# A change to a kernel

A Trainium2 kernel in raw Bass. Each change is traced through the code before it is run; then its result is given, and at the end why.

## The inputs

From the reference program:

~~~python
D_MODEL = 1024
BATCH = 1
SEQ = 256
DEPTH = 1
GRID_W = 64
MEM_LEN = 256
HG_HEADS = 8
HG_DIM = 128
HG_WIDTH = HG_HEADS * HG_DIM
HG_CHUNK = 64
NA_HEADS = 8
NA_DIM = 64
NA_WIDTH = NA_HEADS * NA_DIM
NA_KH = 8
NA_KW = 16
CA_HEADS = 4
CA_DIM = 128
CA_WIDTH = CA_HEADS * CA_DIM
N_BRANCH = 3
D_FF = 2816
CONV_W = 3
EPS = 1e-6
F_FLOOR = 1e-12
MASK_NEG = -1e30
IN_SIZES = (HG_WIDTH,) * 5 + (NA_WIDTH,) * 3 + (CA_WIDTH,) + (D_MODEL,) * N_BRANCH
IN_COLS = sum(IN_SIZES)
DEPTH_2 = 2
N_MIXERS = 2
N_RWKV_LAYERS = (DEPTH_2 + 1) // 2
N_GMLP_LAYERS = DEPTH_2 // 2
N_MEM = 256
RWKV_HEAD = 64
RWKV_HEADS = D_MODEL // RWKV_HEAD
LORA_DECAY = 64
LORA_AAA = 64
LORA_GATE = 160
GN_EPS = 64e-5
GMLP_CHUNK = 128
GMLP_WIDTH = 2 * D_MODEL
GMLP_GROUP_DIM = 128
GMLP_GROUPS = GMLP_WIDTH // GMLP_GROUP_DIM
XATTN_HEADS = 4
XATTN_HEAD_DIM = D_MODEL // XATTN_HEADS
RMS_EPS = 1e-6
_drawn_inputs = setup_inputs
def setup_inputs(seed=0):
    out = dict(first_inputs(seed))
    for name, value in second_inputs(seed + 1).items():
        if name != "x":
            out[name + "_2"] = value
    return out
def setup_inputs(seed=0):
    import zlib
    import numpy as np
    out = dict(_drawn_inputs(seed))
    spreads = {}
    factors = {'norm_mix': 3.487,
     'hg_gnorm': 4.847,
     'na_rpb': 3.557,
     'mem_norm': 8.0,
     'conv_b': 5.129,
     'mem_norm_2': 6.436,
     'xattn_norm_2': 8.0,
     'rwkv_w1_2': 4.467,
     'rwkv_w2_2': 4.595,
     'rwkv_k_k_2': 3.447,
     'rwkv_ln_b_2': 8.0,
     'gmlp_v_norm_2': 6.969,
     'ffn2_norm_2': 3.661,
     'gmlp_b_s_2': 2.883}
    for name, (base, spread) in spreads.items():
        noise = np.random.default_rng([zlib.crc32(name.encode()), seed]).standard_normal(out[name].shape)
        drawn = base * np.exp(spread * noise) if base else spread * noise
        out[name] = __import__('jax').numpy.asarray(drawn.astype(out[name].dtype))
    for name, factor in factors.items():
        out[name] = (out[name] * factor).astype(out[name].dtype)
    return out
~~~

## The kernel

This version passes the check below. Parts that the changes do not touch are left out, as marked.

~~~python
from contextlib import ExitStack
import numpy as np
import concourse.bass as bass
from concourse import mybir
F32 = mybir.dt.float32
F32R = mybir.dt.float32r
I32 = mybir.dt.int32
ALU = mybir.AluOpType
ACT = mybir.ActivationFunctionType
AX = mybir.AxisListType.X
P = 128
D = 1024
# ... lines 13 to 15 left out
FF = 2816
FIT = FF // 256
# ... lines 18 to 32 left out
BANKS = 4
# ... lines 34 to 88 left out
consts_in ones_in params_in first_in x_in mem_in mem_rest mem_root mem2_in bias_in bias_rest rows_in out_done piece_done high_done low_done op_high op_low u_evac
# ... lines 90 to 97 left out
rw_std rw_out fin_gain fin_log fin_inv fin_log2 fin_logs fin_std gm_vnorm gm_vstd gm_vout0 gm_vout1 gm_mask gm_mix gm_mixed gm_root gm_up
# ... lines 99 to 126 left out
def build(nc, a):
    ctx = ExitStack()
    with ctx:
        def sb(name, shape):
            return ctx.enter_context(nc.sbuf_tensor(name, shape, F32))
        t = Bag()
        def both(name, pages=1):
# ... lines 134 to 148 left out
        t.wl = [ctx.enter_context(nc.sbuf_tensor(f"wl{i}", [P, 1024], F32R)) for i in range(PIECE_SLOTS)]
        t.pages, t.page_r = both("pages", N_PAGES)
        t.page = [t.pages[:, i * FP:(i + 1) * FP] for i in range(N_PAGES)]
        t.const = sb("const", [P, N_CONST])
        t.param = sb("param", [P, N_PARAM + 2 * KT])
        t.rstd = sb("rstd", [P, T])
        t.stat = sb("stat", [P, 48])
        t.lb = sb("lb", [P, 48])
        t.pc = sb("pc", [P, KT * NCH])
        t.centre = sb("centre", [P, P])
        t.zrow = ctx.enter_context(nc.sbuf_tensor("zrow", [P, P], mybir.dt.bfloat16))
        t.ps = ctx.enter_context(nc.psum_tensor("ps", [P, 8, 512], F32))
        s = {n: ctx.enter_context(nc.semaphore(n)) for n in SEM_NAMES}
        s["raw_in"] = [ctx.enter_context(nc.semaphore(f"raw_in{i}")) for i in range(RAW_SLOTS)]
        block = ctx.enter_context(nc.Block())
        @block.sync
        def _(sp):
            load_program(sp, a, t, s)
        @block.tensor
        def _(pe):
            tensor_program(pe, t, s)
        @block.scalar
        def _(act):
            scalar_program(act, a, t, s)
        @block.vector
        def _(dve):
            vector_program(dve, t, s)
        @block.gpsimd
        def _(pool):
            pool_program(pool, t, s)
def cst(t, name, rows=P):
    return t.const[0:rows, CCOL[name]:CCOL[name] + 128]
def folded(t, name):
    return t.const[:, CCOL[name]:CCOL[name] + CH]
def par(t, name, i=0, n=1):
    c = PCOL[name] + i
    return t.param[:, c:c + n]
def tiles(ap, n=KT):
    return ap.rearrange("p (n t) -> p n t", n=n)
def load_program(sp, a, t, s):
    def load(n, slot, first=False):
        if not first:
            sp.wait_ge(s["low_done"], n * 2 - 2)
        src = a.stream[n] if isinstance(n, int) else a.stream[bass.ds(n, 1)].rearrange("a p n -> p (a n)")
        sp.dma_start(t.raw[slot][:], src).then_inc(s["raw_in"][slot], 16)
    half = FP // 2
    sp.dma_start(t.page[0][:, 0:half], a.mem_t[:, 0:half]).then_inc(s["mem_in"], 16)
    sp.dma_start(t.param[:, 0:N_PARAM], a.params).then_inc(s["params_in"], 16)
    sp.dma_start(t.raw[0][:, 0:half], a.stream[0][:, 0:half]).then_inc(s["first_in"], 16)
    sp.dma_start(t.page[0][:, half:FP], a.mem_t[:, half:FP]).then_inc(s["mem_rest"], 16)
    sp.dma_start(t.raw[0][:, half:FP], a.stream[0][:, half:FP]).then_inc(s["raw_in"][0], 16)
    sp.dma_start(t.const[:, 0:P], a.consts[:, 0:P]).then_inc(s["ones_in"], 16)
    load(1, 1, first=True)
    sp.dma_start(t.x[:], a.x_t).then_inc(s["x_in"], 16)
    sp.dma_start(t.const[:, P:N_CONST], a.consts[:, P:N_CONST]).then_inc(s["consts_in"], 16)
    def bias(n):
        row, h = n // NA_H, n % NA_H
        part = slice(NA_COLS * (1 - row % 2), NA_COLS * (2 - row % 2))
        dst = t.page[14 + row // 2][part, :].rearrange("p (h r c) -> p h r c", h=NA_H, r=4)
        sp.dma_start(dst[:, h], a.bias_window(h, row)).then_inc(s["bias_rest" if row // 2 else "bias_in"], 16)
    windows = T // NA_COLS * NA_H
    for k in range(windows // 2):
        load(RAW_SLOTS + k, k % RAW_SLOTS)
        for n in range(4 * (k - 4), min(4 * (k - 3), windows)) if k >= 4 else ():
            bias(n)
    rounds = N_BLK // RAW_SLOTS
    with sp.Fori(1 + windows // 2 // RAW_SLOTS, rounds) as i:
        for k in range(RAW_SLOTS):
            load(i * RAW_SLOTS + k, k)
    for n in range(rounds * RAW_SLOTS, N_BLK):
        load(n, n % RAW_SLOTS)
    for q in range(4):
        c = slice(q * 512, (q + 1) * 512)
        sp.wait_ge(s["norm_out"], KT * (len(PLAIN) - 1) + 2 * q + 2)
        sp.dma_start(a.out[:, c], t.h[:, c]).then_inc(s["out_done"], 16)
def tensor_program(pe, t, s):
    ps = t.ps
    def split_mm(out, w, act, start, stop, weights_move=False):
        for q, (x, y) in enumerate(((0, 0), (0, 1), (1, 0))):
# ... lines 228 to 233 stand in the diff
        return t.wh[i], t.wl[i]
    def bank_free(n):
        if not isinstance(n, int) or n >= BANKS:
            pe.wait_ge(s["u_evac"], n - (BANKS - 1))
    def up_piece(n, bank, b, hf, act, name=None, at_=None):
        if hf == 0:
            bank_free(n)
        w = piece(b, hf) if at_ is None else piece(*at_)
        for kk in range(4):
            k = 4 * hf + kk
            operand_part(name, k)
            for j in range(2):
                cols = slice(kk * 256 + j * P, kk * 256 + (j + 1) * P)
                mm = split_mm(ps[:, bank, j * T:(j + 1) * T], [x[:, cols] for x in w],
                              [x[:, k * T:(k + 1) * T] for x in act],
                              start=hf == 0 and j == 0 and kk == 0, stop=k == KT - 1)
        mm.then_inc(s["piece_done"], 1)
    def token_piece(n, bank, b, hf, act, name=None):
        if hf == 0:
            bank_free(n)
        w = piece(b, hf)
        for kk in range(4):
            k = 4 * hf + kk
            operand_part(name, k)
            for tb in range(TB):
                mm = split_mm(ps[:, bank, tb * 256:(tb + 1) * 256], [x[:, kk * 256:(kk + 1) * 256] for x in w],
                              [x[:, k * T + tb * P:k * T + (tb + 1) * P] for x in act],
                              start=hf == 0 and tb == 0 and kk == 0, stop=k == KT - 1, weights_move=True)
        mm.then_inc(s["piece_done"], 1)
    def up_block(n, bank, b, act, name=None, between=lambda: None):
        for hf in range(2):
            if hf:
                between()
            up_piece(n, bank, b, hf, act, name)
    def wide_block(n, bank, b, name=None, between=lambda: None):
        bank_free(n + 1)
        for hf in range(2):
            if hf:
                between()
            wh, wl = piece(b, hf)
            for run in ((0, 1), (2, 3)) if name and hf else (range(4),):
                for part in range(2):
                    for kk in run:
                        k = 4 * hf + kk
                        if part == 0:
                            operand_part(name, k)
                        for j in range(2):
                            cols = slice(kk * 256 + j * P, kk * 256 + (j + 1) * P)
                            if part == 0:
                                mm = pe.matmul(ps[:, bank + j, :], wh[:, cols], t.norm_r[:, 2 * k * T:2 * (k + 1) * T],
                                               start=k == 0, stop=False, skip_group_check=True)
                            else:
                                mm = pe.matmul(ps[:, bank + j, T:2 * T], wl[:, cols], t.sq_r[:, k * T:(k + 1) * T],
                                               start=False, stop=k == KT - 1, skip_group_check=True)
            mm.then_inc(s["piece_done"], 1)
    def token_block(n, bank, b, act, name=None):
        for hf in range(2):
            token_piece(n, bank, b, hf, act, name)
    def half_project(seg, act, first, count=2):
        for n in range(first, first + count):
            bank_free(SEG[seg] + n)
            w = piece(BLK[seg] + n // 2, n % 2)
            for j in range(2):
                for k in range(4):
                    mm = split_mm(ps[:, (SEG[seg] + n) % BANKS, j * T:(j + 1) * T],
                                  [x[:, k * 256 + j * P:k * 256 + (j + 1) * P] for x in w],
                                  [x[:, k * T:(k + 1) * T] for x in act], start=j == 0 and k == 0, stop=k == 3)
            mm.then_inc(s["piece_done"], 1)
    def project(seg, act, first=0, n=4, groups=1, token=False, name=None):
        n0, b0 = SEG[seg] + first, BLK[seg] + first
        body = token_block if token else up_block
        if groups > 1:
            with pe.Fori(0, groups) as i:
                for k in range(n):
                    body(i * n + (n0 + k), (n0 + k) % BANKS, At(i * n + (b0 + k), b0 + k), act)
            return
        for k in range(n):
            body(n0 + k, (n0 + k) % BANKS, b0 + k, act, None if k else name)
    def operand_part(name, k):
        if name and k % 2 == 0:
            pe.wait_ge(s["op_low"], 4 * OPERAND[name] + (k // 2 + 1))
    def operand(name):
        pe.wait_ge(s["op_low"], 4 * (OPERAND[name] + 1))
    def norm_sum(name):
        parts, bank = norm_partial(t, name), 6 if name == "mem2" else 4
        pe.wait_ge(s["norm_part"], 2 * NORM[name] + 2)
        pe.matmul(ps[:, bank, 0:T], cst(t, "ones"), parts[:, 0:T], start=True, stop=True).then_inc(s["norm_sum"], 1)
    def first_norm_sum(name):
        pe.wait_ge(s["fin_gain"], 3)
        pe.wait_ge(s["norm_sq"], 2 * NORM[name] + 2)
        for k in range(KT):
            mm = pe.matmul(ps[:, 5, 0:T], t.page[3][:, k * P:(k + 1) * P], t.page[12][:, k * T:(k + 1) * T],
                           start=k == 0, stop=k == KT - 1)
        mm.then_inc(s["fin_gain"], 1)
    norm_parts = (t.sq_r, t.h_r)
    def ffn(f, seg, name):
        n, b = SEG[seg], BLK[seg]
        def down(step, blk, buf):
            pe.wait_ge(s["hidden_ready"], step + (f * FIT + 1))
            hid = hidden_parts(t, buf)
            for k in range(2):
                w = piece(blk, k)
                for j in range(KT):
                    mm = split_mm(ps[:, 4 + j // 2, (j % 2) * T:(j % 2 + 1) * T], [x[:, j * P:(j + 1) * P] for x in w],
                                  [x[:, k * T:(k + 1) * T] for x in hid], start=False, stop=False)
                mm.then_inc(s["piece_done"], 1)
        def sums():
            norm_sum(name)
        up_block(n, n % BANKS, b, norm_parts, name)
        up_block(n + 1, (n + 1) % BANKS, b + 1, norm_parts, between=sums)
        pe.wait_ge(s["norm_var"], NORM[name] + 1)
        pe.wait_ge(s["zero_row"], 1)
        for bank in range(4, 8):
            pe.matmul(ps[:, bank, 0:1], t.zrow[:, :], t.zrow[:, 0:1], start=True, stop=True,
                      skip_group_check=True)
        trips = (FIT - 1) // 2
        with pe.Fori(0, trips - 1) as i:
            for k in range(2):
                r = b + 2 + 3 * k
                for j in range(2):
                    m = n + 2 + 2 * k + j
                    up_block(i * 4 + m, m % BANKS, At(i * 6 + (r + j), r + j), norm_parts)
                down(i * 2 + k, At(i * 6 + (r + 2), r + 2), k)
        r = b + 2 + 6 * (trips - 1)
        for j in range(4):
            m = n + 2 + j + 4 * (trips - 1)
            up_block(m, m % BANKS, r + j, norm_parts)
# ... lines 361 to 366 stand in the diff
            for k in range(2):
                mm = split_mm(ps[:, 4 + j // 2, (j % 2) * T:(j % 2 + 1) * T], [x[:, j * P:(j + 1) * P] for x in parts[k]],
                              [x[:, k * T:(k + 1) * T] for x in hid], start=False, stop=False)
            if j % 2:
                mm.then_inc(s["acc_done"], 1)
        pe.wait_ge(s["acc_done"], 4 * (f + 1))
        pe.sem_inc(s["piece_done"], 2)
    def swiglu(f, seg, name):
        n, b = SEG[seg], BLK[seg]
        def sums():
            if f == 1:
                norm_sum("mem2")
            norm_sum(name)
            if f == 1:
                first_norm_sum(name)
        for st in range(FIT):
            wide_block(n + 4 * st, n % BANKS, b + 2 * st, None if st else name)
            wide_block(n + 4 * st + 2, (n + 2) % BANKS, b + 2 * st + 1, between=(lambda: None) if st else sums)
        def down_part(w, entries):
            for low_part in range(2):
                for e in entries:
                    jj, k = divmod(e, HT)
                    for j in range(2):
                        cols, bank = slice(e % 4 * 256 + j * P, e % 4 * 256 + (j + 1) * P), down_bank(jj) + j
                        hid = hidden_tile(t, f, k)
                        if low_part:
                            mm = pe.matmul(ps[:, bank, T:2 * T], w[1][:, cols], hid[:, 0:T], start=False,
                                           stop=k == HT - 1, skip_group_check=True)
                        else:
                            mm = pe.matmul(ps[:, bank, :], w[0][:, cols], hid, start=k == 0, stop=False,
                                           skip_group_check=True)
            return mm
        pe.wait_ge(s["norm_var"], NORM[name] + 1)
        for p in range(HT):
            w = piece(b + 2 * FIT + p // 2, p % 2)
            if p == 0:
                pe.wait_ge(s["hidden_ready"], f * FIT + FIT - 2)
            if p == 4:
                pe.wait_ge(s["hidden_ready"], (f + 1) * FIT)
            quarter = 4 * p // HT
            if 4 * p % HT == 0 and quarter >= 2:
                pe.wait_ge(s["x_up"], 4 * f + quarter - 1)
            cut = (4 * p + 3) // HT * HT
            if 4 * p < cut:
                down_part(w, range(4 * p, cut))
                if cut // HT >= 2:
                    pe.wait_ge(s["x_up"], 4 * f + cut // HT - 1)
                mm = down_part(w, range(cut, 4 * p + 4))
            else:
                mm = down_part(w, range(4 * p, 4 * p + 4))
            mm.then_inc(s["piece_done"], 1)
    def attention(head, between, ahead):
        def scores(heads):
            made = [(g, head(g)) for g in heads]
            for g, a in made:
                if a.ready:
                    pe.wait_ge(s["u_evac"], a.ready)
            if heads[0] >= 2:
                pe.wait_ge(s["att_exp"], heads[-1] - 1)
            for qb in range(TB):
                for g, a in made:
                    mm = pe.matmul(ps[:, 4 + g % 2, qb * 256:(qb + 1) * 256], a.q[:, qb * P:(qb + 1) * P], a.k,
                                   start=True, stop=True)
            mm.then_inc(s["att_scores"], len(heads))
        def turn(g):
            pe.wait_ge(s["att_prob"], g + 1)
            if g >= 1:
                pe.wait_ge(s["att_turned_sb"], g)
            for qb in range(TB):
                for mb in range(TB):
                    mm = pe.transpose(ps[:, 6, mb * 256 + qb * P:mb * 256 + (qb + 1) * P],
                                      att_buf(t, g)[:, qb * 256 + mb * P:qb * 256 + (mb + 1) * P], cst(t, "ident"))
            mm.then_inc(s["att_turned"], 1)
        def mix(heads):
            made = [(g, head(g)) for g in heads]
            for g, a in made:
                if a.mix_ready:
                    pe.wait_ge(s["u_evac"], a.mix_ready)
            pe.wait_ge(s["att_turned_sb"], heads[-1] + 1)
            if heads[0] >= 1:
                pe.wait_ge(s["att_low"], heads[0])
            for mb in range(TB):
                for g, a in made:
                    mm = pe.matmul(ps[a.rows, 7, 0:T], a.v(mb), att_turned(t, g)[:, mb * T:(mb + 1) * T],
                                   start=mb == 0, stop=mb == TB - 1, skip_group_check=True)
# ... lines 452 to 494 left out
    for b in range(TB):
        pe.matmul(ps[:, 5, b:b + 1], norm_partial(t, "mem")[:, b * P:(b + 1) * P], cst(t, "ones")[:, 0:1],
                  start=b == 0, stop=True, skip_group_check=True)
# ... lines 498 to 505 left out
    project("w_in", norm_parts, n=16, name="mix0")
    def value_blocks(first_scores):
        project("w_in", norm_parts, first=16, n=1, token=True)
        first_scores()
        project("w_in", norm_parts, first=17, n=1, token=True)
    def projection_piece(k):
        at_ = WOVEN + k // 2
        n = SEG["w_in"] + at_
        (token_piece if 20 <= at_ < 24 else up_piece)(n, n % BANKS, BLK["w_in"] + at_, k % 2, norm_parts)
    attention(branch_head, projection_piece, value_blocks)
    def branch_project(m):
        half_project("na_o", (t.work_r[:, 0:half], t.work_r[:, half:FP]), 2 * m)
    def scores_free(i):
        if i < 4:
            if i == 3:
                pe.wait_ge(s["att_low"], NA_H + CA_H)
            return
        last = i - 4 if i < 16 else 2 * i - 19
        if last < 4:
            pe.wait_ge(s["hg_taken"], last + 1)
        else:
            pe.wait_ge(s["hg_kept"], last - 3)
    def step_scores(i):
        level, hh = HG_STEPS[i]
        keys, queries = hg_buf(t, i)
        if level == "same":
            pe.wait_ge(s["hg_ksum"], 1)
            pe.wait_ge(s["u_evac"], SEG["w_in"] + 12)
            keys, queries = (t.page[n][:, hh * 1024:(hh + 1) * 1024] for n in (2, 0))
        else:
            pe.wait_ge(s["hg_gh"], i - 1)
        scores_free(i)
        for j in range(8):
            at_ = j // 2 * T + j % 2 * P
            if level == 128:
                other = j // 2 * T + (1 - j % 2) * P
                mm = pe.matmul(ps[:, hg_bank(i) + j // 4, (j % 4) * P:(j % 4 + 1) * P], keys[:, at_:at_ + P],
                               queries[:, other:other + P], start=True, stop=True)
                continue
            for par in range(2):
                k_, q_ = at_ + par * CH, at_ + (1 - par if level == CH else par) * CH
                mm = pe.matmul(ps[par * CH:(par + 1) * CH, hg_bank(i), j * CH:(j + 1) * CH], keys[:, k_:k_ + CH],
                               queries[:, q_:q_ + CH], start=True, stop=True)
        mm.then_inc(s["hg_sc"], 1)
    for i in range(len(HG_STEPS)):
        at_ = step_block(i)
        if at_ == 40:
            pe.wait_ge(s["att_low"], NA_H + CA_H)
            branch_project(0)
        elif at_:
            project("w_in", norm_parts, first=at_, n=1)
        if i == len(HG_STEPS) - 1:
            branch_project(1)
        step_scores(i)
    pe.wait_ge(s["hg_joined"], 1)
    for h in range(HG_H):
        if h % 4 == 0:
            pe.wait_ge(s["hg_taken"], 5 + h // 4)
        for qb in range(TB):
            for b in range(TB):
                kept = (t.page[14] if b == qb else t.page[12])[:, (h * 2 + b) * P:(h * 2 + b + 1) * P]
                mm = pe.matmul(ps[:, 4 + h // 2, (h % 2) * T + qb * P:(h % 2) * T + (qb + 1) * P],
                               t.page[1][:, b * D + h * HG_D:b * D + (h + 1) * HG_D], kept, start=b == 0, stop=b == 1)
        if h % 2:
            mm.then_inc(s["hg_av"], 1)
    cross = tuple(t.page_r[5][:, c:c + half] for c in (0, half))
    half_project("ca_o", cross, 0, 1)
    for q in range(4):
        pe.wait_ge(s["hg_sq"], q + 1)
        pe.matmul(ps[:, 4 + q, :], cst(t, "ones"), t.page[6][:, q * 512:(q + 1) * 512],
                  start=True, stop=True).then_inc(s["hg_var"], 1)
    half_project("ca_o", cross, 1, 3)
    project("hg_o", (t.page_r[6], t.page_r[13]), name="hg")
    project("w_out", (t.page_r[11], t.page_r[10]), name="merged")
    ffn(0, "ffn0", "ffn0")
    swiglu(1, "ffn1", "ffn1")
    mem2 = (t.page_r[5], t.page_r[6])
    project("mem2_k", mem2, n=1, name="mem2")
    norm_sum("mix1")
    project("mem2_k", mem2, first=1, n=3)
# ... lines 586 to 591 stand in the diff
        w = piece(b, hf)
        for kk in range(4):
            k = 4 * hf + kk
            for bank, name, part in ((4, "rw_w", 0), (5, "rw_a", 0), (6, "rw_g", 1)):
                cols = slice(kk * 256 + part * P, kk * 256 + (part + 1) * P)
                mm = split_mm(ps[:, bank, 0:T], [x[:, cols] for x in w],
                              [x[:, k * T:(k + 1) * T] for x in mix_parts(t, name)], start=k == 0, stop=k == KT - 1)
        mm.then_inc(s["piece_done"], 1)
    w = piece(b + 1, 0)
    for k in range(KT):
        mm = split_mm(ps[:, 7, 0:T], [x[:, k * P:(k + 1) * P] for x in w],
                      [x[:, k * T:(k + 1) * T] for x in mix_parts(t, "rw_g")], start=k == 0, stop=k == KT - 1)
    mm.then_inc(s["piece_done"], 1)
    def read_block(k):
        n, b = SEG["rw_r"] + k, BLK["rw_r"] + 1 + k
        for hf in range(2):
            at_ = (BLK["rw_r"] + hf, 1 - hf) if k == 0 else (b, hf)
            up_piece(n, n % BANKS, b, hf, mix_parts(t, "rw_r"), None if k else "rw_r", at_)
    read_block(0)
    operand("lora")
    w = piece(BLK["rw_r"] + 1, 1)
    for which in range(2):
        for j in range(KT):
            if which and j % 2 == 0:
                pe.wait_ge(s["lora_out"], j // 2 + 1)
            mm = split_mm(ps[:, 4 + j // 2, (j % 2) * T:(j % 2 + 1) * T], [x[:, j * P:(j + 1) * P] for x in w],
                          [x[:, which * T:(which + 1) * T] for x in inner], start=True, stop=True)
            if j % 2:
                mm.then_inc(s["lora_mm"], 1)
    pe.wait_ge(s["lora_mm"], 8)
    pe.sem_inc(s["piece_done"], 1)
    read_block(1)
    for q in range(4):
        pe.wait_ge(s["rw_kk2"], q + 1)
        if q == 0:
            pe.wait_ge(s["lora_out"], 8)
        pe.matmul(ps[:, 4 + q, :], cst(t, "head_ones"), t.page[13][:, q * 512:(q + 1) * 512],
                  start=True, stop=True).then_inc(s["rw_kksum"], 1)
    read_block(2)
    read_block(3)
    w = (*piece(BLK["lora2"], 0), *piece(BLK["lora2"], 1))
    for j in range(KT):
        if j % 2 == 0:
            pe.wait_ge(s["rw_kkfloor"], j // 2 + 1)
        for c in range(2):
            mm = split_mm(ps[:, 4 + j // 2, (j % 2) * T:(j % 2 + 1) * T], [x[:, j * P:(j + 1) * P] for x in w[2 * c:2 * c + 2]],
                          [x[:, (2 + c) * T:(3 + c) * T] for x in inner], start=c == 0, stop=c == 1)
    mm.then_inc(s["piece_done"], 2)
    project("mem2_v", mem2, n=1, token=True)
    for q in range(4):
        if q == 0:
            pe.wait_ge(s["rw_bonus_in"], 1)
            pe.wait_ge(s["lora_out"], 9)
        pe.matmul(ps[:, 4 + q, :], cst(t, "head_ones"), t.work[:, q * 512:(q + 1) * 512],
                  start=True, stop=True).then_inc(s["rw_bonus_sum"], 1)
    project("mem2_v", mem2, first=1, n=2, token=True)
    def turn_tokens(q):
        src = (t.page[4], t.page[11], t.page[9])[q // 4]
        b, c0 = q % 4 // 2, q % 2 * 4
        if q == 0:
            pe.wait_ge(s["rw_dec"], 1)
        if q == 8:
            pe.wait_ge(s["u_evac"], SEG["rw_v"] + 4)
            pe.wait_ge(s["rw_centre"], 1)
        if q < 4:
            pe.wait_ge(s["rw_bonus_sb"], q + 1)
        else:
            pe.wait_ge(s["rw_t_sb"], q - 3)
        for c in range(4):
            made = ps[:, 4 + q % 4, c * P:(c + 1) * P]
            tokens = src[:, (c0 + c) * T + b * P:(c0 + c) * T + (b + 1) * P]
            if q >= 8:
                mm = pe.matmul(made, tokens, t.centre[:], start=True, stop=True)
            else:
                mm = pe.transpose(made, tokens, cst(t, "ident"))
        mm.then_inc(s["rw_t"], 1)
    project("rw_v", mix_parts(t, "rw_v"), n=2, name="rw_v")
    for q in range(8):
        turn_tokens(q)
# ... lines 671 to 686 left out
        bank = 4 * (g % 2) + 2
# ... lines 688 to 698 left out
        bank = 4 * (g % 2)
# ... lines 700 to 714 left out
        bank, level, inv = 4 * (g % 2), rw_level(t, g), rw_inverse(t, g)
# ... lines 716 to 721 left out
        bank, y, inv = 4 * (g % 2) + 2, rw_product(t, g), rw_inverse(t, g)
# ... lines 723 to 734 left out
        bank, y, inv = 4 * (g % 2) + 2, rw_product(t, g), rw_inverse(t, g)
# ... lines 736 to 755 left out
    def next_level(g0, before, lv, second=invert_z):
# ... lines 757 to 784 left out
    def value_part(n_, c, e, start):
        par, b = n_ % 2, n_ // 2
        return pe.matmul(ps[home(c, par), 2 * (c // 4) + e, rhs_at(n_, c)], unit(RW_M(t), c, e, b)[rows[par]],
                         vt[rows[par], token_cols(b, c, e)], start=start, stop=False, skip_group_check=True)
# ... lines 789 to 793 left out
                        for p in range(2):
                            mm = value_part(2 * b + par, 4 * p + 2 * h + (p ^ phase), par ^ turn,
                                            phase == 0 and b == 0 and h == 0)
        return mm
    def key_part(n_, p):
        po, b = rows[n_ % 2], n_ // 2
        for c in stream(p):
            for e in range(2):
                at_ = c % 4 * CH
                pe.matmul(ps[rows[e], 5 + 2 * p, at_:at_ + CH], kt_[po, token_cols(b, c, e)], vt[po, token_cols(b, c, e)],
                          start=at_ == 0, stop=False, skip_group_check=True)
    def stream(p):
        return range(4 * p, 4 * p + 4)
    def state_part(n_, p):
        par, b = n_ % 2, n_ // 2
        pe.wait_ge(s[f"rw_s{p}"], n_)
        for c in stream(p):
            tok = halves(c, b)[par]
            for e in range(2):
                mm = pe.matmul(ps[home(c, par), 2 * p + e, rhs_at(n_, c)], A[rows[e], tok],
                               rw_state(t, n_)[rows[e], c * CH:(c + 1) * CH], start=False, stop=True,
                               skip_group_check=True)
        mm.then_inc(s[f"rw_rhs{p}"], 1)
    def solve(n_, p):
        par, b = n_ % 2, n_ // 2
        pe.wait_ge(s[f"rw_rhs_sb{p}"], n_ + 1)
        for h in range(2):
            for e in range(2):
                for odd in range(2):
                    c = 4 * p + 2 * h + odd
                    at_, out_ = p * 256 + e * P + h * CH, 256 + (2 * e + h) * CH
                    mm = pe.matmul(ps[rows[par], 4 + 2 * p + odd, out_:out_ + CH], rw_turned(t, c, e, b)[home(c, par)],
                                   rw_rhs(t)[home(c, par), at_:at_ + CH], start=not odd or n_ == NCH - 1, stop=True,
                                   skip_group_check=True)
        mm.then_inc(s[f"rw_u{p}"], 1)
    def push(n_, p):
        par, b = n_ % 2, n_ // 2
        pe.wait_ge(s[f"rw_u_sb{p}"], n_ + 1)
        for c in stream(p):
            for e in range(2):
                at_ = c % 4 * CH
                mm = pe.matmul(ps[rows[e], 5 + 2 * p, at_:at_ + CH], bt[rows[par], token_cols(b, c, e)],
                               usb[rows[par], used(b, c, e)], start=False, stop=True, skip_group_check=True)
        mm.then_inc(s[f"rw_ds{p}"], 1)
    begun = set()
    def read(n_, c, e, left, right):
        key = (c // 2, e)
        at_ = c % 2 * T + n_ * CH
        mm = pe.matmul(ps[rows[e], c // 2, at_:at_ + CH], left, right, start=key not in begun, stop=False,
                       skip_group_check=True)
        begun.add(key)
        return mm
    def read_tokens(half_, turn):
        for b in range(TB):
            for source, matrix in ((vt, RW_RK(t)), (usb, RW_RB(t))):
                for c in range(2):
                    for e in range(2):
                        for par in range(2):
                            c_ = 4 * half_ + c + 2 * (par ^ turn)
                            cols = token_cols(b, c_, e) if source is vt else used(b, c_, e)
                            mm = read(2 * b + par, c_, e, source[rows[par], cols], unit(matrix, c_, e, b)[rows[par]])
        return mm
    def read_state(n_):
        for c in range(KT):
            for e in range(2):
                mm = read(n_, c, e, rw_state(t, n_)[rows[e], c * CH:(c + 1) * CH],
                          R[rows[e], halves(c, n_ // 2)[n_ % 2]])
        return mm
    pe.wait_ge(s["rw_masked"], KT // 2)
    pe.wait_ge(s["rw_zt_sb"], inv_at(2, last) + 1)
    value_parts(0).then_inc(s["rw_phase"], 1)
    pe.wait_ge(s["rw_zt_sb"], inv_at(3, last) + 1)
    for p in range(2):
        key_part(0, p)
    pe.wait_ge(s["rw_phase"], 1)
    value_parts(1).then_inc(s["rw_phase"], 1)
    for n_ in range(NCH):
        for p in range(2):
            if n_ > 0:
# ... lines 873 to 883 stand in the diff
    pe.wait_ge(s["rw_masked"], 3 * (KT // 2))
    for p in range(2):
        pe.wait_ge(s[f"rw_u_sb{p}"], NCH)
    pe.wait_ge(s["rw_turn"], 1)
    for half_ in range(2):
        read_tokens(half_, 0).then_inc(s["rw_turn"], 1)
    for half_ in range(2):
        pe.wait_ge(s["rw_turn"], 2 + half_)
        read_tokens(half_, 1).then_inc(s["rw_yt"], 1)
    for q in range(4):
# ... lines 894 to 899 stand in the diff
        def scores(h):
            pe.wait_ge(s["u_evac"], SEG[f"xq{i}"] + h + 1)
            for qb in range(TB):
                for c in range(2):
                    cols = (2 * h + c) * T
                    mm = pe.matmul(ps[:, memory_bank(i, "score", h), qb * 256:(qb + 1) * 256], t.page[0][:, cols + qb * P:cols + (qb + 1) * P],
                                   t.page[14][:, cols:cols + T], start=c == 0, stop=c == 1)
            mm.then_inc(s["att_scores"], 1)
        def turn(h):
            pe.wait_ge(s["att_prob"], g0 + h + 1)
            if h >= 2:
                pe.wait_ge(s["att_turned_sb"], g0 + h - 1)
            for qb in range(TB):
                for mb in range(TB):
                    mm = pe.transpose(ps[:, memory_bank(i, "turned", h), mb * 256 + qb * P:mb * 256 + (qb + 1) * P],
                                      memory_probs(t, h)[:, qb * 256 + mb * P:qb * 256 + (mb + 1) * P], cst(t, "ident"))
            mm.then_inc(s["att_turned"], 1)
        def mix(h):
            pe.wait_ge(s["att_turned_sb"], g0 + h + 1)
            if h >= 2:
                pe.wait_ge(s["att_low"], g0 + h - 1)
            for c in range(2):
                for mb in range(TB):
                    at_ = mb * D + h * XA_D + c * P
                    mm = pe.matmul(ps[:, memory_bank(i, "out", h), c * T:(c + 1) * T], t.page[15][:, at_:at_ + P],
                                   memory_turned(t, h)[:, mb * T:(mb + 1) * T], start=mb == 0, stop=mb == TB - 1)
            mm.then_inc(s["att_out"], 1)
        return scores, turn, mix
    def memory_attention(i, name):
        project(f"xq{i}", norm_parts, n=1, name=name)
        project(f"xq{i}", norm_parts, first=1, n=1)
        norm_sum(name)
        project(f"xq{i}", norm_parts, first=2, n=1)
        scores, turn, mix = memory_heads(i)
        scores(0)
        project(f"xq{i}", norm_parts, first=3, n=1)
        scores(1)
        scores(2)
        turn(0)
        scores(3)
        for h in range(1, XA_H):
            turn(h)
            mix(h - 1)
        mix(XA_H - 1)
        for k in range(4):
            n = SEG[f"xo{i}"] + k
            bank_free(n)
            for hf in range(2):
                w = piece(BLK[f"xo{i}"] + k, hf)
                for kk in range(4):
                    c = 4 * hf + kk
                    if k == 0 and c % 2 == 0:
                        pe.wait_ge(s["att_low"], NA_H + CA_H + XA_H * i + c // 2 + 1)
                    for j in range(2):
                        mm = split_mm(ps[:, n % BANKS, j * T:(j + 1) * T],
                                      [x[:, kk * 256 + j * P:kk * 256 + (j + 1) * P] for x in w],
                                      [t.page_r[q][:, c * T:(c + 1) * T] for q in (2, 1)],
                                      start=c == 0 and j == 0, stop=c == KT - 1)
                mm.then_inc(s["piece_done"], 1)
    memory_attention(0, "x0")
    swiglu(2, "ffn2", "ffn2")
    swiglu(3, "ffn3", "ffn3")
    project("gm_u", norm_parts, n=2, name="mix2")
    pe.wait_ge(s["norm_part"], 2 * NORM["mix2"] + 2)
    for b in range(TB):
        pe.matmul(ps[:, 5, b:b + 1], norm_partial(t, "mix2")[:, b * P:(b + 1) * P], cst(t, "ones")[:, 0:1],
                  start=b == 0, stop=True, skip_group_check=True)
    norm_sum("mix2")
    project("gm_v", norm_parts, groups=2, token=True)
    def mix_quarters(qs):
        for q in qs:
            mix_pair(q)
    def mix_pair(q):
        if q % 2 == 0:
            pe.wait_ge(s["gm_vout0"], q // 2 + 1)
            pe.wait_ge(s["gm_vout1"], q // 2 + 1)
        if q >= 4:
            pe.wait_ge(s["gm_mixed"], q - 3)
        for j in range(4):
            g, b = 2 * q + j // 2, j % 2
# ... lines 980 to 1017 left out
def ends(st):
    return isinstance(st, int) and st == FIT - 1
def last_down(f):
    return BLK[f"ffn{f}"] + 3 * FIT - 1
# ... lines 1022 to 1030 left out
    both = t.page_r[page][:, st % 2 * 4 * T:(st % 2 + 1) * 4 * T].rearrange("p (k a t) -> p k a t", a=2, t=T)
# ... lines 1032 to 1133 left out
def norm_table(t, s):
# ... lines 1135 to 1137 left out
    rows = {
        "mem": (t.page[0], (s["mem_in"], 16, 0), ("mem_norm", 0), t.page[1]),
        "mix0": (x, (s["x_in"], 16, 0), ("norm_mix", 0), low),
        "ffn0": (x, (s["u_evac"], seg["w_out"] + 2, 2), ("norm_ffn", 0), h),
# ... lines 1142 to 1144 left out
        "x0": (x, (s["u_evac"], seg["rw_o"] + 2, 2), ("xattn_norm_2", 0), h),
        "ffn2": (x, (s["u_evac"], seg["xo0"] + 2, 2), ("ffn2_norm_2", 0), h),
        "ffn3": (x, (s["x_up"], 8 + 2, 2), ("ffn1_norm_2", 8), h),
        "mix2": (x, (s["x_up"], 12 + 2, 2), ("mix_norm_2", 8), low),
        "x1": (x, (s["u_evac"], seg["gm_o"] + 2, 2), ("xattn_norm_2", 8), h),
        "ffn4": (x, (s["u_evac"], seg["xo1"] + 2, 2), ("ffn2_norm_2", 8), h),
# ... lines 1151 to 1157 left out
def scalar_program(act, a, t, s):
    ps = t.ps
# ... lines 1160 to 1185 left out
    def norm_squares(name, dst, halves=(0, 1)):
        i = NORM[name]
        src, (sem, first, step), _, _ = norms[name]
# ... lines 1189 to 1226 left out
    def late_quarter(name, q):
        src, (sem, first, step), gain, _ = norms[name]
# ... lines 1229 to 1243 left out
    def take(n, bank, b, dst, func=ACT.Copy):
# ... lines 1245 to 1248 left out
        f(dst, src, func).then_inc(s["u_evac"], 1)
# ... lines 1250 to 1337 left out
    for k in range(2):
# ... lines 1339 to 1342 left out
        act.wait_ge(s["u_evac"], n)
# ... lines 1344 to 1347 left out
        ins.then_inc(s["u_evac"], 1)
    def take_sigmoids(at_):
# ... lines 1350 to 1354 left out
        f(t.page[2 + d][:, c], ps[:, n % BANKS, :], ACT.Sigmoid, scale=-1.0).then_inc(s["u_evac"], 1)
# ... lines 1356 to 1433 left out
    for i in range(len(HG_STEPS)):
# ... lines 1435 to 1442 left out
        if i == len(HG_STEPS) - 2:
            act.wait_ge(s["u_evac"], SEG["w_in"] + 40)
# ... lines 1445 to 1478 left out
    def hidden_high(fi, st, k):
        act.wait_ge(s["hidden_made"], st + (fi * FIT + 1))
        f(hidden_parts(t, k)[0], t.work[:, k * 512:(k + 1) * 512], ACT.Copy).then_inc(s["hidden_high"], 1)
    def ffn(fi, seg, early, late, prev=None, end=lambda *step: None):
        b = BLK[seg]
        trips = (FIT - 1) // 2
# ... lines 1485 to 1529 left out
    def conv_middle(st, tile, k, half):
        act.wait_ge(s["u_evac"], st * 2 + (SEG["ffn0"] + half + 1))
# ... lines 1532 to 1550 left out
    def swiglu(fi, seg, prev=None, first=3, then=None):
# ... lines 1552 to 1556 left out
        def hidden_high(st):
            act.wait_ge(s["hidden_made"], st + (fi * FIT + 1))
            f(hidden_pair(t, fi, st)[0], tiles(t.work[:, st % 2 * 512:(st % 2 + 1) * 512], 2),
              ACT.Copy).then_inc(s["hidden_high"], 1)
        for st in range(FIT):
# ... lines 1562 to 1571 left out
            act.wait_ge(s["gate_scaled"], st + ((fi - 1) * FIT + 1))
# ... lines 1573 to 1576 left out
        d = b + 2 * FIT
        for k in range(FIT - 1):
# ... lines 1579 to 1617 left out
    def take_read(k):
        n = SEG["rw_r"] + k
        act.wait_ge(s["piece_done"], 2 * (BLK["rw_r"] + 1 + k) + (1 if k == 0 else 2))
        f(t.page[7][:, k * 512:(k + 1) * 512], ps[:, n % BANKS, :], ACT.Copy).then_inc(s["u_evac"], 1)
# ... lines 1622 to 1712 left out
    for q in range(4):
# ... lines 1714 to 1717 left out
        f(t.page[2][:, c], t.page[2][:, c], ACT.Exp, scale=-0.5).then_inc(s["rw_std"], 1)
# ... lines 1719 to 1770 left out
    def gate_gelu(k):
        c = slice(k * 512, (k + 1) * 512)
        act.wait_ge(s["u_evac"], (SEG["gm_u"] + k if k < 2 else SEG["gm_w"] + k - 2) + 1)
# ... lines 1774 to 1777 left out
    for k in range(8):
# ... lines 1779 to 1784 left out
        ins.then_inc(s["u_evac"], 1)
        act.wait_ge(s["u_evac"], n + 1)
# ... lines 1787 to 1818 left out
def vector_program(dve, t, s):
    ps = t.ps
# ... lines 1821 to 1867 left out
    def norm_scale(name, rstd=None):
        src, _, gain, dst = norms[name]
# ... lines 1870 to 1881 left out
    def late_quarters(name, quarters):
        src, _, gain, _ = norms[name]
# ... lines 1884 to 1902 left out
    def residual(seg, first=0, n=4, then=None):
        for k in range(first, first + n):
# ... lines 1905 to 1911 left out
            tt(t.x[:, c], ps[:, n_ % BANKS, :], t.x[:, c], ALU.add).then_inc(s["u_evac"], 1)
# ... lines 1913 to 2007 left out
    for k in range(2):
        dve.wait_ge(s["piece_done"], 2 * (BLK["mem_k"] + k) + 2)
        tt(t.page[10][:, k * 512:(k + 1) * 512].rearrange("p (n t) -> p n t", n=2),
           ps[:, (SEG["mem_k"] + k) % BANKS, :].rearrange("p (n t) -> p n t", n=2),
           mem2_rstd(t).unsqueeze(1).broadcast_to([P, 2, T]), ALU.mult).then_inc(s["u_evac"], 1)
# ... lines 2013 to 2019 left out
    def forget(d):
        dve.wait_ge(s["u_evac"], SEG["w_in"] + 4 * (d + 1))
# ... lines 2022 to 2126 left out
    def gated(m):
        seg, gate = (("na_o", 8), ("ca_o", 9))[m // 2]
        dve.wait_ge(s["att_gates"], m // 2 + 1)
        for k in (m % 2 * 2, m % 2 * 2 + 1):
# ... lines 2131 to 2134 left out
            tt(dst[:, c], ps[:, n % BANKS, :], t.page[gate][:, c], ALU.mult).then_inc(s["u_evac"], 1)
            dve.wait_ge(s["u_evac"], n + 1)
# ... lines 2137 to 2186 left out
    for k in range(4):
# ... lines 2188 to 2191 left out
        tt(t.work[:, c], ps[:, n % BANKS, :], t.page[2][:, c], ALU.mult).then_inc(s["u_evac"], 1)
        dve.wait_ge(s["u_evac"], n + 1)
# ... lines 2194 to 2198 left out
    def hidden(fi, st, k, make, between=lambda: None):
# ... lines 2200 to 2204 left out
        dve.wait_ge(s["hidden_high"], st + (fi * FIT + 1))
# ... lines 2206 to 2221 left out
    def ffn(fi, seg, early, step, links, prev=None, end=lambda st, k: None):
        trips = (FIT - 1) // 2
# ... lines 2224 to 2270 left out
    def conv_scale(st, k, half):
        dve.wait_ge(s["piece_done"], 2 * BLK["ffn0"] + 2 + 2 * half if isinstance(st, int) and st == 0
                    else st * 6 + (2 * BLK["ffn0"] + 2 * half - 2 * ends(st)))
        scaled(t.page[13][:, k * 1024 + half * 512:k * 1024 + (half + 1) * 512],
               ps[:, (SEG["ffn0"] + 2 * k + half) % BANKS, :].rearrange("p (n t) -> p n t", n=2),
               2).then_inc(s["u_evac"], 1)
# ... lines 2277 to 2298 left out
    def swiglu(fi, seg, prev=None, then=None, after=lambda q: None):
        n0, b = SEG[seg], BLK[seg]
        late_norm(seg, prev)
        def whole(out, bank, done):
# ... lines 2303 to 2305 left out
            dve.sem_inc(s["u_evac"], 2)
        for st in range(FIT):
            k, done = st % 2, 2 * ((fi - 1) * FIT + st)
# ... lines 2309 to 2322 left out
            dve.wait_ge(s["gate_ready"], st + ((fi - 1) * FIT + 1))
# ... lines 2324 to 2328 left out
            dve.wait_ge(s["hidden_high"], st + (fi * FIT + 1))
            tt(low_, tiles(plain, 2), high_.bitcast(F32), ALU.subtract).then_inc(s["hidden_ready"], 1)
        d = b + 2 * FIT
# ... lines 2332 to 2338 left out
        for k in range(FIT - 1):
# ... lines 2340 to 2391 left out
    dve.wait_ge(s["u_evac"], SEG["rw_k"] + 4)
# ... lines 2393 to 2435 left out
    dve.wait_ge(s["u_evac"], SEG["rw_r"] + 4)
# ... lines 2437 to 2472 left out
    for g0 in range(0, KT // 2, 2):
# ... lines 2474 to 2487 left out
        if g0 == 0:
            dve.wait_ge(s["rw_bonus_sb"], 4)
            dve.wait_ge(s["u_evac"], SEG["rw_v"] + 4)
# ... lines 2491 to 2509 left out
        dve.tensor_copy(used_pairs(t, po, b, 0), made_pairs(t, po, 0)).then_inc(s["rw_u_sb0"], 1)
# ... lines 2511 to 2524 left out
    def normed(q):
        c = slice(q * 512, (q + 1) * 512)
        dve.wait_ge(s["rw_std"], q + 1)
# ... lines 2528 to 2567 left out
    def memory_attention(i, then, prev=None):
# ... lines 2569 to 2571 left out
        def query(k):
# ... lines 2573 to 2575 left out
            scaled(t.page[0][:, k * 512:(k + 1) * 512],
                   ps[:, (SEG[f"xq{i}"] + k) % BANKS, :].rearrange("p (n t) -> p n t", n=2),
                   2).then_inc(s["u_evac"], 1)
# ... lines 2579 to 2588 left out
    def gate_half(k):
        n, b = (SEG["gm_u"] + k, BLK["gm_u"] + k) if k < 2 else (SEG["gm_w"] + k - 2, BLK["gm_w"] + k - 2)
        dve.wait_ge(s["piece_done"], 2 * b + 2)
        scaled(t.pages[:, k * 512:(k + 1) * 512],
               ps[:, n % BANKS, :].rearrange("p (n t) -> p n t", n=2), 2).then_inc(s["u_evac"], 1)
# ... lines 2594 to 2633 left out
    for q in range(4):
# ... lines 2635 to 2639 left out
        tt(t.x[:, c], ps[:, (SEG["gm_o"] + q) % BANKS, :], t.x[:, c], ALU.add).then_inc(s["u_evac"], 1)
# ... lines 2641 to 2649 left out
def pool_program(pool, t, s):
    for col, value in ((COL_EPS, EPS), (COL_GN_EPS, GN_EPS)):
        pool.memset(t.stat[:, col:col + 1], value)
    pool.memset(t.zrow[:], 0.0).then_inc(s["zero_row"], 1)
# ... lines 2654 to 2722 left out
def ffn_blocks(up, down, gated=True):
    a, b = k_blocks(up[:, :FF]), k_blocks(up[:, FF:])
    if gated:
        c = down.reshape(HT, P, 4, 256).transpose(2, 0, 1, 3).reshape(FIT, 8, P, 256)
        return [x for pair in zip(a, b) for x in pair] + list(c.transpose(0, 2, 1, 3).reshape(FIT, P, 2048))
    c = list(down.reshape(FIT, 2, P, D).transpose(0, 2, 1, 3).reshape(FIT, P, 2 * D))
    blocks = [a[0], b[0]]
    for k in range(1, FIT):
# ... lines 2731 to 2733 left out
def weight_stream(i):
# ... lines 2735 to 2763 left out
    for name, _, n in SEGMENTS:
# ... lines 2765 to 2767 left out
def param_table(i):
    cols = [i[name].reshape(-1, P).T for name, _ in PARAMS]
    assert [c.shape[1] for c in cols] == [n for _, n in PARAMS]
# ... lines 2771 to 2798 left out
~~~

## The check

Each version is built for the chip and then run in the instruction-level simulator with its race detector on. The run must end, and the outputs must be finite and agree with the reference within bounds. A version can fail by a data race, a semaphore race, a deadlock, NaN or inf, wrong values, a read of memory that it has not written, or a refusal by the build. The simulator fills memory that was never written with NaN and refuses most reads of bytes that still belong to an earlier tile.

## Change 1, to the kernel above

~~~diff
--- before.py
+++ after.py
@@ -228,6 +228,9 @@
             left, right = (act[y], w[x]) if weights_move else (w[x], act[y])
             mm = pe.matmul(out, left, right, start=start and q == 0, stop=stop and q == 2, skip_group_check=True)
         return mm
+    def idle_products(bank, count, fresh=True):
+        for _ in range(count):
+            pe.matmul(ps[:, bank, 0:P], t.zrow[:], t.zrow[:], start=fresh, stop=True, skip_group_check=True)
     def piece(b, hf):
         pe.wait_ge(s["low_done"], b * 2 + (hf + 1))
         i = (2 * block0(b) + hf) % PIECE_SLOTS
@@ -361,6 +364,9 @@
         for k in range(2):
             down(2 * (trips - 1) + k, r + 4 + k, k)
         last = b + 3 * FIT - 1
+        ended = n + 2 * FIT
+        pe.wait_ge(s["u_evac"], ended - 2)
+        idle_products((ended - 3) % BANKS, 32)
         pe.wait_ge(s["hidden_ready"], (f + 1) * FIT)
         parts, hid = (piece(last, 0), piece(last, 1)), hidden_parts(t, 0)
         for j in range(KT):
@@ -586,6 +592,7 @@
     project("rw_k", mix_parts(t, "rw_k"), name="rw_k")
     project("mem2_u", mem2, n=1, token=True)
     b, inner = BLK["lora"], (t.inner_r, t.work_r)
+    idle_products(7, 36)
     for name in ("rw_w", "rw_a", "rw_g"):
         operand(name)
     for hf in range(2):
@@ -873,11 +880,14 @@
                 state_part(n_, p)
             if 0 < n_ < NCH - 1:
                 key_part(n_, p)
+        idle_products(4, 5)
         for p in range(2):
             solve(n_, p)
         if n_ < NCH - 1:
+            idle_products(0, 5, False)
             for p in range(2):
                 push(n_, p)
+            idle_products(0, 5, False)
     for n_ in range(1, NCH):
         mm = read_state(n_)
     mm.then_inc(s["rw_turn"], 1)
@@ -894,6 +904,8 @@
         pe.wait_ge(s["rw_sq"], q + 1)
         pe.matmul(ps[:, 4 + q, :], cst(t, "head_ones"), t.sq[:, q * 512:(q + 1) * 512],
                   start=True, stop=True).then_inc(s["rw_var"], 1)
+    pe.wait_ge(s["rw_std"], 1)
+    idle_products(4, 30)
     project("rw_o", (t.page_r[10], t.page_r[7]), name="rw_o")
     def memory_heads(i):
         g0 = NA_H + CA_H + XA_H * i
~~~

### Trace

1. The hunks, in order.
- H1 adds `idle_products(bank, count, fresh)`: bf16 matmuls of `t.zrow` by `t.zrow` into `ps[:, bank, 0:P]` with `start=fresh`. No waits, no increments.
- H2, in `ffn`: waits `u_evac >= ended - 2`, then 32 fresh products into bank `(ended - 3) % 4`.
- H3, before the lora operands: 36 fresh products into bank 7.
- H4, RWKV chunk loop: 5 fresh products into bank 4 before `solve`, and 5 accumulating products into bank 0 on each side of `push`.
- H5: waits `rw_std >= 1`, then 30 fresh products into bank 4.

2. H1. `zrow` is `[P, P]` bf16 in SBUF and the output is 128 fp32 columns inside one bank, so the operands are legal. Its writer is `pool.memset(t.zrow[:], 0.0).then_inc(s["zero_row"], 1)`, which covers the whole tile. `pe.wait_ge(s["zero_row"], 1)` in `ffn` precedes every new call.

3. H2. FIT = 2816 // 256 = 11, so `ended = n + 22` and the up blocks are n to n+21. `trips` = 5: blocks n and n+1, four loop trips covering n+2 to n+17, then n+18 to n+21. Bank `(n+19) % 4` holds block n+19. `bank_free(m)` waits `u_evac >= m - 3` to free block m−4, so count c means blocks up to c−1 are evacuated. The new wait `n + 20` therefore covers block n+19, and `conv_scale` raises `u_evac` on the reading instruction itself. Blocks n+20 and n+21 sit in other banks. The accumulators are in banks 4–7, whose written-bits a fresh product into banks 0–3 leaves alone. The count needs `piece_done` from up and down blocks already issued, so it is reachable.

4. H3. Who last touched bank 7? `swiglu(1)` writes `down_bank(jj) + j`, whose definition is left out, and the vector engine signals its quarters by `x_up`. Inside `swiglu` TensorE waits `x_up` only up to `4*f + 2`. Afterwards it runs `project("mem2_k")`, `norm_sum("mix1")` (waiting `norm_part`) and `project("rw_k", ..., name="rw_k")` (waiting `op_low`). The mix1 row of `norm_table` is left out; the printed rows after a swiglu (`"ffn3"`, `"mix2"`) take `t.x` gated on `x_up`. The `rw_k` operand waits run to k = 6, all eight feature tiles, and these derive from the updated `t.x`. That chain follows the reads of the down banks. The next real write, `split_mm(ps[:, 7, 0:T], ..., start=k == 0)`, overwrites the zeros.

5. H4, bank 4. `solve` writes `ps[rows[par], 4 + 2*p + odd, out_:out_ + CH]` with `out_ = 256 + (2e+h)*64`, columns 256–511. For p = 0 the even units go to bank 4 and the odd ones to bank 5, beside `key_part` and `push` at columns 0–255. The Trainium skill, PSUM — Partial Sum Buffer, states that two engines on one bank and quadrant collide even at disjoint columns. So the question is whether `dve.tensor_copy(used_pairs(...), made_pairs(t, po, 0)).then_inc(s["rw_u_sb0"], 1)` has finished.
- n_ = 0: the bank's earlier users are the inversion steps, followed by the waits `rw_zt_sb >= inv_at(2, last)+1` and `inv_at(3, last)+1`; their readers are left out. The old first write, `solve(0,0)`, waited `rw_rhs_sb0 >= 1`, and the products now precede that wait.
- n_ = 1: `push(0,0)` waited `rw_u_sb0 >= 1`, so the copy of chunk 0 is complete.
- n_ = 3 (four `read` slots of CH in T = 256): `push(2,0)` waited `rw_u_sb0 >= 3`.
Clearing bank 4's bits costs nothing, since even `solve` matmuls have `start=True`. Bank 5's open group is a different zero region.

6. H4, bank 0, values. `value_part` and `state_part` write `ps[home(c, par), 2*(c//4) + e, rhs_at(n_, c)]`; bank 0 is p = 0, e = 0. With `start=False` the product adds zero where the bit is set, which preserves the value. Where the bit is clear it writes zero and sets the bit, and a later accumulate gives the same sum. Finished values in columns 0–127 have their bits set.

7. H4, bank 0, ordering. The reader of chunk n_'s right-hand side signals `rw_rhs_sb0`; its lines are left out. Before `push`, `solve(n_, 0)` has waited `rw_rhs_sb0 >= n_+1`. The next read follows `rw_rhs0` raised by `state_part(n_+1, 0)`, issued after both sets of products. The Trainium skill, TensorE: Matmul & The Clock Gate, states that matmuls start and end in program order, so that increment follows them. For n_ = 0, 1, 2 the products lie between two reads. For n_ = 3 none are issued, and `read` restarts bank 0 through `start=key not in begun`.

8. H5. `rw_var` q = 0 fills bank 4. `rw_std` is raised by the `Exp` on `t.page[2][:, c]`, in place, so it consumes what an earlier instruction of that loop put there. The instruction reading the bank is left out; `normed` waits on `rw_std` likewise. The count 1 means quarter 0, while quarters 1–3 are in banks 5–7. The next user, `norm_sum("x0")`, starts fresh.

9. Weighing. No printed line yields a fault. H2, the later trips of H4 and the bank-0 products close on quoted waits. The riskiest access is `idle_products(4, 5)` at n_ = 0, ordered only by the `rw_zt_sb` waits, then bank 7 in H3, ordered by the `rw_k` operand waits. A data race there is possible; the forecast is a pass.

Verdict before the run: it passes the check (chance of passing: 70 in 100).

### Result

The version passed the check. It also gave the right result on a Trainium2 chip.

## Why change 1 passed

A near version failed with a data race:

~~~text
PsumBankConflict: PSUM bank conflict (core 0): DVE READ(ps) and the earlier PE WRITE(ps) both use PSUM bank 4, partitions 0-31, and nothing orders them: the earlier instruction is PE instruction #8286 and engine DVE is only synchronized with PE instructions through #8273.
Prior Instruction I-7977 :  PE Matmult out=[dt.float32@ps_set+2048:[[4096, 128], [1, 128]]] in=[dt.bfloat16@zrow_set:[[128, 128], [1, 128]], dt.bfloat16@zrow_set:[[128, 128], [1, 128]]] start_tensor_calc=True stop_tensor_calc=True tile_size=(128, 128) tile_position=(0, 0) 
[cut]
~~~

From that version to this one:

~~~diff
--- before.py
+++ after.py
@@ -229,7 +229,7 @@
             mm = pe.matmul(out, left, right, start=start and q == 0, stop=stop and q == 2, skip_group_check=True)
         return mm
-    def idle_products(bank, count):
+    def idle_products(bank, count, fresh=True):
         for _ in range(count):
-            pe.matmul(ps[:, bank, 0:P], t.zrow[:], t.zrow[:], start=True, stop=True, skip_group_check=True)
+            pe.matmul(ps[:, bank, 0:P], t.zrow[:], t.zrow[:], start=fresh, stop=True, skip_group_check=True)
     def piece(b, hf):
         pe.wait_ge(s["low_done"], b * 2 + (hf + 1))
@@ -885,8 +885,8 @@
             solve(n_, p)
         if n_ < NCH - 1:
-            idle_products(4, 5)
+            idle_products(0, 5, False)
             for p in range(2):
                 push(n_, p)
-            idle_products(4, 5)
+            idle_products(0, 5, False)
     for n_ in range(1, NCH):
         mm = read_state(n_)
~~~

The easiest place to break is the chunk loop, where TensorE and VectorE share PSUM banks. `solve(n_, 0)` writes bank 4 and raises `rw_u0`; VectorE then reads that bank. The near version put `idle_products(4, 5)` directly behind `solve`. Those writes follow the increment and precede the `rw_u_sb0` wait in `push`, so nothing orders them with the read.

The message fits. The `zrow` matmul writes at offset 2048 = 4 × 512, bank 4. VectorE is synchronized through #8273 and the write is #8286. The gap of 13 likely equals the 8 matmuls of `solve(n_, 1)` plus 5 products. The 8 matmuls of `push(n_, 1)` plus the second call give the same count, but `push` writes banks 5 and 7, and that call follows the `rw_u_sb0` wait. The reader is likely the `tensor_copy` of `made_pairs(t, po, 0)`.

The rule comes from the message and from the Trainium skill, PSUM — Partial Sum Buffer: two engines on one bank and quadrant must be ordered, even at disjoint columns. The near version on a chip: not run.

`idle_products(0, 5, False)` keeps it right. Bank 0 is free once `solve` has waited `rw_rhs_sb0 >= n_ + 1`, and `state_part` raises `rw_rhs0` behind the products. `start=fresh` with `False` leaves the written-bits of bank 0 uncleared, so later `state_part` matmuls still add onto the `value_part` sums. The remaining `idle_products(4, 5)` stands before `solve`, behind the previous `push` and its `rw_u_sb0` wait for n_ ≥ 1; at n_ = 0 there is no previous `push`.

The trace in hindsight. Steps 5 and 7 decided it: for n_ ≥ 1 the bank 4 products follow `push`'s `rw_u_sb0` wait, and the bank 0 products lie between `rw_rhs_sb0` and the next `rw_rhs0`.

Step 9 is unsupported in "ordered only by the `rw_zt_sb` waits": `pe.wait_ge(s["rw_masked"], KT // 2)` also stands before that call, and the lines that show which wait covers bank 4's last reader are left out.

Left-out lines carried step 4 (`down_bank`, the mix1 row), step 5 at n_ = 0 (the inversion readers), step 6 (`home`, `rhs_at`), step 7 (the reader behind `rw_rhs_sb0`) and step 8 (the reader of bank 4). The pass settles these doubts for the race detector, and the chip run gave right values.

To carry over. When filler matmuls without waits are added, find for each call the target bank's reader on another engine, and check that the call lies after a wait on that reader and before the increment that releases the next read. In a bank with an open accumulation the zero filler must not set `start`.
